# A change to a kernel

A Trainium2 kernel in raw Bass. Each change is traced through the code before it is run; then its result is given, and at the end why.

## The inputs

From the reference program:

~~~python
D_MODEL = 1024
BATCH = 1
SEQ = 512
DEPTH = 2
MIX_WIDTH = D_MODEL
GDN_HEADS = 4
GDN_DK = D_MODEL // 8
GDN_DV = D_MODEL // 8
GDN_CONV = 4
GDN_CHUNK = 64
GDN_QK = GDN_HEADS * GDN_DK
GDN_V = GDN_HEADS * GDN_DV
SC_WIDTH = D_MODEL // 4
SC_CONV = 3
DIFF_HEADS = 4
DIFF_DV = D_MODEL // 16
DIFF_DQK = DIFF_DV // 2
DIFF_QK = DIFF_HEADS * 2 * DIFF_DQK
DIFF_V = DIFF_HEADS * DIFF_DV
ATTN_BLOCK = 128
REL_BUCKETS = 32
REL_MAX_DIST = 128
PEER_HEADS = 8
PEER_KEYS = 128
PEER_EXPERTS = PEER_KEYS * PEER_KEYS
PEER_TOPK = 16
PEER_DKEY = D_MODEL // 4
PEER_BLOCK = 128
EPS = 1e-6
IN_SPLITS = (GDN_QK, GDN_QK, GDN_V, GDN_V, GDN_HEADS, GDN_HEADS,
             SC_WIDTH, SC_WIDTH, SC_WIDTH,
             DIFF_QK, DIFF_QK, DIFF_V)
IN_WIDTH = 2 * GDN_QK + 2 * GDN_V + 2 * GDN_HEADS + 3 * SC_WIDTH + 2 * DIFF_QK + DIFF_V
kernel_name = 'hybrid_gdn_shortconv_diffattn_peer'
_drawn_inputs = setup_inputs
def setup_inputs(seed: int = 0) -> dict:
    key = jax.random.key(seed)
    ks = jax.random.split(key, 20)
    f32 = jnp.float32
    def nrm(k, shape, scale):
        return jax.random.normal(k, shape, f32) * scale
    dt = jnp.exp(jax.random.uniform(ks[6], (DEPTH, GDN_HEADS), f32, math.log(1e-3), math.log(1e-1)))
    return {
        'x': nrm(ks[0], (BATCH, SEQ, D_MODEL), 1.0),
        'rel_bias': nrm(ks[1], (REL_BUCKETS, DIFF_HEADS), 0.5),
        'attn_norm': 1.0 + nrm(ks[2], (DEPTH, D_MODEL), 0.02),
        'w_in': nrm(ks[3], (DEPTH, D_MODEL, IN_WIDTH), D_MODEL ** -0.5),
        'gdn_conv': nrm(ks[4], (DEPTH, GDN_CONV, 2 * GDN_QK + GDN_V), GDN_CONV ** -0.5),
        'gdn_a_log': jnp.log(jax.random.uniform(ks[5], (DEPTH, GDN_HEADS), f32, 1.0, 16.0)),
        'gdn_dt_bias': dt + jnp.log(-jnp.expm1(-dt)),
        'gdn_out_norm': 1.0 + nrm(ks[7], (DEPTH, GDN_DV), 0.02),
        'sc_conv': nrm(ks[8], (DEPTH, SC_CONV, SC_WIDTH), SC_CONV ** -0.5),
        'diff_q_norm': 1.0 + nrm(ks[9], (DEPTH, DIFF_DQK), 0.02),
        'diff_k_norm': 1.0 + nrm(ks[10], (DEPTH, DIFF_DQK), 0.02),
        'diff_lambda': nrm(ks[11], (DEPTH, 4, DIFF_DQK), 0.1),
        'diff_subln': 1.0 + nrm(ks[12], (DEPTH, DIFF_DV), 0.02),
        'w_out': nrm(ks[13], (DEPTH, MIX_WIDTH, D_MODEL), MIX_WIDTH ** -0.5),
        'ffn_norm': 1.0 + nrm(ks[14], (DEPTH, D_MODEL), 0.02),
        'peer_wq': nrm(ks[15], (DEPTH, D_MODEL, PEER_HEADS * PEER_DKEY), D_MODEL ** -0.5),
        'peer_keys': nrm(ks[16], (DEPTH, PEER_HEADS, 2, PEER_KEYS, PEER_DKEY // 2), (PEER_DKEY // 2) ** -0.5),
        'peer_u': nrm(ks[17], (DEPTH, PEER_EXPERTS, D_MODEL), D_MODEL ** -0.5),
        'peer_v': nrm(ks[18], (DEPTH, PEER_EXPERTS, D_MODEL), 0.25),
    }
def setup_inputs(seed=0):
    import zlib
    import numpy as np
    out = dict(_drawn_inputs(seed))
    spreads = {}
    factors = {'gdn_out_norm': 3.085, 'diff_q_norm': 3.234, 'diff_k_norm': 3.213, 'diff_subln': 3.407}
    for name, (base, spread) in spreads.items():
        noise = np.random.default_rng([zlib.crc32(name.encode()), seed]).standard_normal(out[name].shape)
        drawn = base * np.exp(spread * noise) if base else spread * noise
        out[name] = jnp.asarray(drawn.astype(out[name].dtype))
    for name, factor in factors.items():
        out[name] = (out[name] * factor).astype(out[name].dtype)
    return out
~~~

## The kernel

This version passes the check below. Parts that the changes do not touch are left out, as marked.

~~~python
import math
from contextlib import ExitStack
import concourse.bass as bass
import numpy as np
from concourse import mybir
P = 128
D = 1024
SEQ = 512
DEPTH = 2
TILES = SEQ // P
PAIRS = DEPTH * TILES
KC = D // P
EPS = 1e-6
GH = 4
TAPS = 4
SC_TAPS = 3
IN_W = 3592
C_Z, C_B, C_A, C_SC, C_DQ, C_DV = 1536, 2048, 2052, 2056, 2824, 3336
BLK = IN_W // 8
BUCKETS = 32
MASK_ROW = BUCKETS
ROWS_OH = 64
MASKED = -1e30
GW = 1024
STRIP = 896
EXPERTS = 16384
TOPK = 16
PH = 8
K = PH * TOPK
UNIT = 4
HALF = K // 2
NV = HALF // UNIT
EARLY = 4
SLOTS = 16
LEVELS = 7
WSLOTS = 4
W_ITEMS = 28
PG, PA, P_CW, P_SW, P_ON, P_QG, P_SUB, P_NA, P_DT, P_LAM, P_OFF = 0, 1024, 1032, 1080, 1086, 1214, 1278, 1342, 1346, 1350, 1351
P_W = 1352
PROJ = {"solo": (["nT0", "nT1"] + [f"pj{b}" for b in range(4)], [f"pj{b}" for b in range(4, 8)]),
        "lead": (["nT0", "nT1", "kT0", "kT1"] + [f"{n}{b}" for b in range(4) for n in ("pj", "pk")], [f"{n}{b}" for b in range(4, 8) for n in ("pj", "pk")]),
        "follow": ([], [])}
MIXERS = (["sT0", "sT1", "gcum", "grow"]
          + ["cN0", "cN1", "cN2", "qhT", "khT", "kbT", "kk", "qk", "qgT", "X0"]
          + [f"{n}{m}" for m in range(1, LEVELS - 1) for n in ("X", "D", "DT")] + ["dT", "X6", "DT6"]
          + ["wT", "vn", "oo", "sn", "lg00", "lg01", "yT"]
          + [n for h in range(1, 4) for n in (f"lg{h}0", f"lg{h}1", f"aT{h-1}", f"pv{h-1}")] + ["aT3", "pv3", "zT"]
          + ["op0", "op1", "mT0", "mT1"] + [f"wq{i}" for i in range(4)] + [f"qT{i}" for i in range(4)] + [f"sc{i}" for i in range(4)])
SELECT = "sc:G r0:V r1:V r2:CV r3:V r5:V r9:V r11:V r13:V r15:V r17:V r20:V r21:V"
PLAN = {
    "solo": "n0:LVVVVVVVVVVVV n1:UUU pj0:UUUUUU pj1:UUUUUU pj2:UUUUUU pj3:UUUUUU xT:U pj4:UUUU pj5:UUUU pj6:UUUU pj7:UUUUUUUUU conv:U cN:U kbT:U X0:U "
            "L1:UUU L2:UU L3:UU L4:UU L5:UU L6:G vn:CS sn:HV y:V at1:UUUUUV at2:UUUUUV at3:UUUUUV pv3:UUUUUV op0:UUUUUUUUU op1:UUUUUU nm:U "
            "wq0:UUUUUUU wq1:UUUUUUUV wq2:UUUUUUU wq3:UUUUUUUV " + SELECT,
    "lead": "n0:L n1:UUUUUUUU pj0:UUUUUUU pj1:UUUUUUUV pj2:UUUUUUU pj3:UUUUUUUV xT:U pj4:UUUU pj5:UUUUV pj6:UUUUV pj7:UUUUUUUUU conv:V "
            "cN:UV kbT:UV X0:V L1:UUUV L2:UV L3:UV L4:UGV L5:U L6:UUS vn:UUUUUC sn:HV y:V at1:UUUUUV at2:UUUUUV at3:UUUUUV pv3:UUUUU op0:UUUUUUUU op1:UUUUUV nm:U "
            "wq0:UUUUUU wq1:UUUUUV wq2:UUUUU wq3:UUUUV " + SELECT,
    "follow": "n0:LUUUUUUV pj0:UUUU pj1:UUUU pj2:UUUU pj3:UUUU xT:UUV pj4:UU pj5:UUV pj6:UU pj7:UUV conv:UUV cN:UUV kbT:UUV "
              "X0:UUV L1:UUUV L2:UU L3:UUV L4:UU L5:UUV L6:UUU vn:UUUUUUU sn:UUUV y:GSH at1:CUUUU at2:UUUUUVV at3:UUUUUVV pv3:UUUUUVV op0:UUUUUUUUUV op1:UUUUUU nm:UU "
              "wq0:UUUUUUU wq1:UUUUUUU wq2:UUUUUUU wq3:UUUUUUUV " + SELECT,
    None: "end:L" + "UUUUUV" * 12 + "UUUUGUUUUSHUUUUC" + "UUUUV" * 14 + "GVVC" + "V" * NV}
def sequence(plan, first=False):
    out, row, n = [], 0, dict.fromkeys("ULHGCS", 0)
    n["V"] = EARLY
    for part in plan.split():
        where, kinds = part.split(":")
        for kind in kinds:
            if not (first and kind == "V" and n["V"] < NV):
                out.append((where, kind, n[kind], row))
                row += {"U": 1, "V": UNIT}.get(kind, 0)
            n[kind] += 1
    assert n["U"] == K and n["V"] in (2 * NV + EARLY, 3 * NV) and [n[k] for k in "LHGCS"] == [1, 1, 2, 2, 1] and row % SLOTS == 0
    return out
def rows_of(seq):
    return [(kind, n) for _, kind, n, _ in seq for _ in range({"U": 1, "V": UNIT}.get(kind, 0))]
ORDER = {**{m: sequence(PLAN[m]) for m in PLAN}, "first": sequence(PLAN["solo"], True)}
LAST = rows_of(ORDER["solo"])[-SLOTS:]
assert all(rows_of(ORDER[m])[-SLOTS:] == LAST for m in ("first", "lead", "follow"))
QUARTER = P // UNIT
WBUFS = 4
AHEAD = 2
BANKS = 4
TAIL_PRODUCTS = {**{f"op{b}": 16 + 2 * b for b in range(2)}, **{f"wq{b}": 20 + 2 * b for b in range(4)}}
PRODUCTS = {"solo": {**{f"pj{b}": 2 * b for b in range(8)}, **TAIL_PRODUCTS}, "lead": {**{f"pk{b}": 2 * b for b in range(8)}, **TAIL_PRODUCTS},
            "follow": TAIL_PRODUCTS}
FIRST_ITEM = {"solo": 0, "lead": 0, "follow": 16}
BANK, FULL = {}, {}
# ... lines 87 to 90 left out
def build(nc, x, rel_bias, attn_norm, w_in, gdn_conv, gdn_a_log, gdn_dt_bias, gdn_out_norm, sc_conv, diff_q_norm,
# ... lines 92 to 94 left out
    ALU = mybir.AluOpType
    ACT = mybir.ActivationFunctionType
    AX = mybir.AxisListType.X
    ctx = ExitStack()
    with ctx:
        def sb(name, cols, dt=f32):
            return ctx.enter_context(nc.sbuf_tensor(name, [P, cols], dt))
        def sem(name):
            return ctx.enter_context(nc.semaphore(name))
# ... lines 104 to 110 left out
        proj, projB = sb("proj", IN_W), sb("projB", IN_W)
        par = sb("par", P_W)
        state = sb("state", GH * P)
        strip = sb("strip", 4 * STRIP)
# ... lines 115 to 130 left out
        work = [ctx.enter_context(nc.psum_tensor(f"work{b}", [P, 512], f32)) for b in range(BANKS)]
        accs = ctx.enter_context(nc.psum_tensor("accs", [P, D], f32))
        n2U = ctx.enter_context(nc.psum_tensor("n2U", [P, D], f32))
# ... lines 134 to 144 left out
            def __init__(self, sets, always=()):
                self.sets, self.always = sets, always
            def __getitem__(self, key):
                return self.always[key] if key in self.always else self.sets[cur[0]][key]
        S = Turn([{n: sem(f"{n}_{p}") for n in late_names} for p in range(2)], {n: sem(n) for n in step_names})
        full = Turn([[sem(f"bank_full{b}_{p}") for b in range(BANKS)] for p in range(2)])
        free = Turn([[sem(f"bank_free{b}_{p}") for b in range(BANKS)] for p in range(2)])
        TURN = {"solo": 0, "lead": 0, "follow": 1, None: 0}
        def turn(a, first):
            cur[0] = 1 if first else TURN[a]
        def stale():
            p = 1 - cur[0]
            return list(S.always.values()) + list(S.sets[p].values()) + full.sets[p] + free.sets[p]
# ... lines 158 to 168 left out
        def v3(ap, b, c):
            return ap.rearrange("p (b c) -> p b c", b=b, c=c)
        def rep(ap, axis, n):
            s = list(ap.shape)
            return ap.unsqueeze(axis).to_broadcast(s[:axis] + [n] + s[axis:])
        def layer(j):
            return j // TILES
        def cut(ap, size, i):
            return ap[:, bass.ds(i * size, size)]
        conv_x, conv_y, sT, xs, tapv = ar[:, 0:1572], ar[:, 1572:3108], ar[:, 3108:3876], ar[:, 3876:4136], ar[:, 4136:5672]
        sq, kb, qhT, khT, kbT, qgT = ar[:, 0:1024], ar[:, 1024:1536], ar[:, 1536:2048], ar[:, 2048:2560], ar[:, 2560:3072], ar[:, 3072:3584]
# ... lines 180 to 185 left out
        win, lgs, aTs, qTa, dsq = ar[:, 0:2048], ar[:, 2048:4096], ar[:, 4096:5120], n2A[:, 0:256], n2A[:, 256:768]
        od, odsq = proj[:, 0:256], proj[:, 256:512]
# ... lines 188 to 195 left out
        lmax, lneg, lsum, lrec = small[:, 108:116], small[:, 116:124], small[:, 124:132], small[:, 132:140]
        lcoef, ccur, gsum = small[:, 140:144], small[:, 144:145], small[:, 146:154]
# ... lines 198 to 203 left out
        def wslot(i, n):
            s = (i % WSLOTS) * 2048
            return wring[:, s:s + 4 * n].rearrange("p (k n) -> p k n", k=4)
        def schedule(eng, step):
            step(0, "solo", False)
            step(1, "solo", True, True)
            with eng.Fori(2, PAIRS - 1, 2) as t:
                step(t, "lead", True)
                step(t + 1, "follow", True)
            step(PAIRS, None, True)
        def items_before(t, mode):
            if mode == "solo":
                return W_ITEMS * t
            both = 2 * W_ITEMS - FIRST_ITEM["follow"]
            return both // 2 * (t - int(mode == "follow")) + (2 * W_ITEMS - both) + (W_ITEMS if mode == "follow" else 0)
        mode = ["solo"]
        def raw():
            return projB if mode[0] == "follow" else proj
        def par_of(l):
            return (par[:], par1)[l]
        def order(a, first):
            return ORDER["first" if first else a]
        def units_v(t, q):
            return 2 * NV * (t - 1) + q - NV
        def halves(ap, c):
            return ap[:, HALF * c:HALF * c + HALF].rearrange("p (j q) -> p q j", q=UNIT)
        def quarter(i):
            return slice(QUARTER * i, QUARTER * i + QUARTER)
        def columns(c, o):
            return slice(HALF * c + NV * o, HALF * c + NV * o + NV)
        def row_count(t, row, first):
            return 16 * (row // SLOTS + 1 + (0 if first else 2 * K // SLOTS * (t - 1) - UNIT * (NV - EARLY) // SLOTS))
        def unit_of(q):
            return (q - NV) % (2 * NV)
        block = ctx.enter_context(nc.Block())
        @block.sync
        def _(sp):
            h3, x3 = hbuf[:].rearrange("p (t d) -> p t d", t=TILES), x[0].rearrange("(t p) d -> p t d", p=P)
            sp.dma_start(h3[:, 0:1], x3[:, 0:1]).then_inc(pro_load, 16)
            sp.dma_start(par[:, PA:PA + KC], attn_norm[0].rearrange("(k p) -> p k", p=P), allow_slow_non_contiguous=True).then_inc(pro_gain, 16)
            sp.dma_start(bucket_of[0:ROWS_OH], bucket_onehot).then_inc(pro_bias, 16)
            sp.dma_start(bias_of[0:BUCKETS], rel_bias).then_inc(pro_bias, 16)
# ... lines 246 to 288 left out
        def _(pool):
            n = [0]
            def link(ins):
                n[0] += 1
                ins.then_inc(pro_pool, 1)
                pool.wait_ge(pro_pool, n[0])
# ... lines 295 to 338 left out
            def gather(table, idx, row):
                s = row % SLOTS
                nc.gpsimd.indirect_dma_start(ring[:, s * D:(s + 1) * D], None, table, bass.IndirectOffsetOnAxis(ap=idx, axis=0)).then_inc(row_in[s], 16)
            def step(t, a, gathered, first=False):
                if not gathered:
# ... lines 344 to 362 left out
        def _(act):
            now = [0]
            def filled(name):
                b, o = BANK[mode[0]][name]
                if name in PRODUCTS[mode[0]]:
                    act.wait_ge(w_used, items_before(now[0], mode[0]) + PRODUCTS[mode[0]][name] - FIRST_ITEM[mode[0]] + 2)
                else:
                    act.wait_ge(full[b], FULL[mode[0]][name])
                return work[b]
            def empty(name, dst, cols, scale=None, src=None):
                w = filled(name)
                s = w[:, 0:cols] if src is None else src(w)
                kw = {} if scale is None else {"scale": scale}
                nc.scalar.activation(dst, s, ACT.Copy, **kw).then_inc(free[BANK[mode[0]][name][0]], 1)
            def got(name, dst):
                empty(name, dst, 512)
            def got_normed(name, dst, i):
                w = filled(name)
                for k in range(4):
                    ins = nc.scalar.activation(dst[:, P * k:P * k + P], w[:, P * k:P * k + P], ACT.Copy, scale=par[:, PA + 4 * i + k:PA + 4 * i + k + 1])
                ins.then_inc(free[BANK[mode[0]][name][0]], 1)
            roots = [0]
            def root(n):
                roots[0] += 1
                act.wait_ge(S["var_ready"], roots[0])
                nc.scalar.activation(sd[:, 0:n], var[:, 0:n], ACT.Sqrt).then_inc(S["sd_ready"], 1)
            def coef_blocks(t, first, q):
                if not (first and q < NV + WBUFS):
                    act.wait_ge(usedV, units_v(t, q + 1 - WBUFS))
                if q % NV == 0:
                    act.wait_ge(S["coef_ready"], q // NV)
                for r in range(UNIT):
                    d, kk = UNIT * (q % WBUFS) + r, UNIT * unit_of(q) + r
                    nc.scalar.activation(wv[:, d * QUARTER:(d + 1) * QUARTER], stack[:], ACT.Copy, scale=coefR[:, kk:kk + 1]).then_inc(blocks_ready, 1)
            def blocks_to(t, first, q):
                for i in range(q if q % NV == 0 else q + AHEAD, min(q + AHEAD, q // NV * NV + NV - 1) + 1):
                    coef_blocks(t, first, i)
            def stage_a(j, mix, u):
# ... lines 401 to 419 left out
                def proj_out(b):
                    mix(f"pj{b}")
                    if follow:
                        return
                    empty(f"pj{b}", proj[:, b * BLK:(b + 1) * BLK], BLK)
                    if lead:
                        empty(f"pk{b}", projB[:, b * BLK:(b + 1) * BLK], BLK)
                for b in range(4):
                    proj_out(b)
                for i in range(3):
                    empty(f"xT{i}", v3(conv_x, 12, 131)[:, 4 * i:4 * i + 4, 3:131], 512, src=lambda w: v3(w[:], 4, P))
                mix("xT")
                proj_out(4)
# ... lines 433 to 443 left out
                got("sT0", sT[:, 0:512])
                empty("sT1", sT[:, 512:768], 256)
                mix("conv")
                empty("gcum", small[:, 84:92], 8)
                act.wait_ge(S["gc_ready"], 1)
                nc.scalar.activation(eg, gc, ACT.Exp).then_inc(S["eg_ready"], 1)
# ... lines 450 to 453 left out
                for i in range(3):
                    got(f"cN{i}", proj[:, 512 * i:512 * i + 512])
                mix("cN")
                root(8)
                mix("kbT")
                got("qhT", qhT)
                got("khT", khT)
                got("kbT", kbT)
                got("qgT", qgT)
                mix("X0")
                for m in range(1, LEVELS):
                    mix(f"L{m}")
                    if m == 3:
                        root(16)
                    if m == LEVELS - 1:
                        w = filled("dT")
                        jj = j % TILES
                        nc.scalar.activation(qTa, w[:, 0:256], ACT.Copy)
                        kdst = v3(keyT[:], 2, SEQ)[:, :, bass.ds(jj * P, P)]
                        nc.scalar.activation(kdst, v3(w[:, 256:512], 2, P), ACT.Copy).then_inc(free[BANK[mode[0]]["dT"][0]], 1)
                        nc.scalar.activation(vcache[:, bass.ds(jj * 256, 256)], raw()[:, C_DV:C_DV + 256], ACT.Copy).then_inc(S["kv_stored"], 1)
                    got(f"X{m}", xm)
                empty("wT", nwT, 512, scale=-1.0)
                got("vn", vnew)
                got("oo", osb)
                mix("vn")
                mix("sn")
                root(4)
                if not u:
                    act.wait_ge(pro_strip, 64)
                for h in range(4):
                    o = h * STRIP + 384
                    jj = j % TILES
                    nc.scalar.activation(win[:, 512 * h:512 * h + 512], strip[:, bass.ds(o - 128 * jj, 512)], ACT.Copy).then_inc(S["window_ready"], 1)
                got("yT", nT[:, 0:512])
                mix("y")
                for h in range(4):
                    for m in range(2):
                        act.wait_ge(S["lg_ready"], 2 * h + m + 1)
                        o = ((h % 2) * 2 + m) * 512
                        nc.scalar.activation(lgs[:, o:o + 512], lgs[:, o:o + 512], ACT.Exp, bias=lneg[:, 2 * h + m:2 * h + m + 1],
                                             accum_out=lsum[:, 2 * h + m:2 * h + m + 1]).then_inc(S["exp_ready"], 1)
                    if h:
                        mix(f"at{h}")
                        got(f"aT{h-1}", aTs[:, 512 * ((h - 1) % 2):512 * ((h - 1) % 2) + 512])
                        empty(f"pv{h-1}", od[:, 64 * (h - 1):64 * h], 64)
                got("aT3", aTs[:, 512:1024])
                empty("pv3", od[:, 192:256], 64)
                mix("pv3")
                root(4)
                empty("zT", nT[:, 768:1024], 256)
                mix("op0")
                mix("op1")
                act.wait_ge(S["lg_ready"], 8)
                if not u:
                    act.wait_ge(pro_scr, 16 * 7)
                act.dma_start(keysT, keys_scr[bass.ds(layer(j), 1)].rearrange("o p n -> p (o n)")).then_inc(S["keys_loaded"], 16)
                mix("nm")
                act.wait_ge(S["h_copied"], {"solo": 2, "lead": 3, "follow": 1}[mode[0]])
                nc.scalar.activation(junk, n2A[:], ACT.Square, accum_out=ssq[:, 0:1]).then_inc(S["ssq_ready"], 1)
                root(1)
                for i in range(2):
                    got(f"mT{i}", nT[:, 512 * i:512 * i + 512])
# ... lines 517 to 526 left out
                if follow:
                    act.wait_ge(S["normed"], 1)
                    act.dma_start(par[:], par_scr[1:2].rearrange("o p n -> p (o n)")).then_inc(S["par_loaded"], 16)
                for c in range(2):
                    for i in range(8):
# ... lines 532 to 537 left out
            def by_quarter(dst, src, c):
                for q in range(UNIT):
                    for o in range(UNIT):
                        ins = nc.scalar.activation(halves(dst, c)[quarter(o), q, :], src[quarter(q), columns(c, o)], ACT.Copy)
                return ins
            def row_numbers(t, first, c):
                if c and not first:
                    act.wait_ge(usedV, units_v(t, NV))
                act.wait_ge(idx_ready, 2 * t - 1 + c)
                by_quarter(idxR[:], idxU, c).then_inc(idxR_ready, 1)
            def coefs(c):
                act.wait_ge(S["gated"], c + 1)
                by_quarter(coefR[:], hid, c).then_inc(S["coef_ready"], 1)
            def gelu(t, c):
                act.wait_ge(usedU, K * (t - 1) + HALF * (c + 1))
                h = hid[:, HALF * c:HALF * c + HALF]
                nc.scalar.activation(h, h, ACT.Gelu).then_inc(S["gelu_ready"], 1)
            def finish(t, a):
                if a == "follow":
                    act.wait_ge(S["par_loaded"], 16)
                act.drain().then_inc(act_end, 1)
                act.wait_ge(step_go, t + 1)
                act.sem_inc(met, 1)
            def exps():
                act.wait_ge(pro_misc, 16 * 17)
                for l in range(DEPTH):
                    na = par_of(l)[:, P_NA:P_NA + 4]
                    nc.scalar.activation(na, na, ACT.Exp).then_inc(pro_exp, 1)
                act.wait_ge(pro_lam, 1)
                nc.scalar.activation(small[:, 0:4], small[:, 0:4], ACT.Exp).then_inc(pro_exp, 1)
            def strips_out():
                for i in range(8):
                    act.wait_ge(pro_pe, i + 1)
                    nc.scalar.activation(keys_out[:, 512 * i:512 * i + 512], idle[i % 4], ACT.Copy).then_inc(pro_act, 1)
            def keys_back(i0):
                act.wait_ge(pro_strip, 64)
                for i in range(i0, i0 + 4):
                    act.wait_ge(pro_pe, 9 + i)
                    nc.scalar.activation(keys_out[:, 512 * i:512 * i + 512], idle[i % 4], ACT.Copy).then_inc(pro_keyT, 1)
            def prepare(name):
                if name == "pj2":
                    exps()
                if name == "conv":
                    strips_out()
                if name in ("at1", "at2"):
                    keys_back(4 * int(name[2]) - 4)
# ... lines 584 to 589 left out
                def mix(name):
                    if not gathered:
                        prepare(name)
                    for where, kind, n, _ in order(a, first):
                        if gathered and where == name and kind == "V":
                            blocks_to(t, first, n)
                        if gathered and where == name and kind == "G":
                            gelu(t, n)
                        if gathered and where == name and kind in "LH":
                            row_numbers(t, first, "LH".index(kind))
                        if gathered and where == name and kind == "C":
                            coefs(n)
# ... lines 602 to 608 left out
        def _(pe):
            def fill(name):
                b, o = BANK[mode[0]][name]
                if o > 1:
                    pe.wait_ge(free[b], o - 1)
                return work[b]
            def filled(name, ins):
                ins.then_inc(full[BANK[mode[0]][name][0]], 1)
            def out_of(name):
                b, o = BANK[mode[0]][name]
                pe.wait_ge(free[b], o)
            def flip(name, blocks, cols=P):
                w = fill(name)
                for i, s in enumerate(blocks):
                    ins = nc.tensor.transpose(w[:, i * P:(i + 1) * P], s, ident[:])
                filled(name, ins)
            def blocks(ap, n):
                return [ap[:, i * P:(i + 1) * P] for i in range(n)]
            def heads(name, pairs):
                w = fill(name)
                for i, (l, r) in enumerate(pairs):
                    ins = nc.tensor.matmul(w[:, i * P:(i + 1) * P], l, r, start=True, stop=True)
                filled(name, ins)
            def rows_v(t, first, q, row):
                if q == NV and not first:
                    pe.wait_ge(S["acc_read"], 1)
                pe.wait_ge(blocks_ready, UNIT * units_v(t, q + 1))
                for r in range(UNIT):
                    pe.wait_ge(row_in[(row + r) % SLOTS], row_count(t, row + r, first))
                for c in range(2):
                    for r in range(UNIT):
                        d, s = UNIT * (q % WBUFS) + r, (row + r) % SLOTS
                        ins = nc.tensor.matmul(acc[c][quarter(r), :], wv[:, d * QUARTER:(d + 1) * QUARTER], ring[:, s * D + 512 * c:s * D + 512 * c + 512],
                                               start=(unit_of(q) == 0), stop=(unit_of(q) == 2 * NV - 1))
                ins.then_inc(usedV, 1)
# ... lines 644 to 656 left out
            def stage_a(j, mix):
# ... lines 658 to 694 left out
                for i in range(3):
                    flip(f"cN{i}", blocks(conv_y[:, 512 * i:512 * i + 512], 4))
                mix("cN")
                pe.wait_ge(S["qk_scaled"], 1)
                flip("qhT", blocks(qn, 4))
                flip("khT", blocks(kn, 4))
                pe.wait_ge(S["kb_ready"], 1)
                flip("kbT", blocks(kb, 4))
                mix("kbT")
                for n in ("qhT", "khT", "kbT"):
                    out_of(n)
                heads("kk", [(khT[:, h * P:(h + 1) * P], kbT[:, h * P:(h + 1) * P]) for h in range(GH)])
                heads("qk", [(khT[:, h * P:(h + 1) * P], qhT[:, h * P:(h + 1) * P]) for h in range(GH)])
                pe.wait_ge(S["qg_ready"], 1)
                flip("qgT", blocks(qn, 4))
                pe.wait_ge(S["mx_ready"], 1)
                heads("X0", [(mxa[:, h * P:(h + 1) * P], ident[:]) for h in range(GH)])
                mix("X0")
                for m in range(1, LEVELS):
                    mx = (mxa, mxb)[m % 2]
# ... lines 715 to 717 left out
                    pe.wait_ge(S["mx_ready"], m + 1)
                    out_of(f"D{m-1}" if m > 1 else "X0")
                    heads(f"X{m}", [(mx[:, h * P:(h + 1) * P], tm[:, h * P:(h + 1) * P]) for h in range(GH)])
                    mix(f"L{m}")
                    out_of(f"X{m}")
                    if m == 1:
                        pe.wait_ge(S["TT_ready"], 1)
                    else:
                        out_of(f"DT{m-1}")
                    if m < LEVELS - 1:
                        heads(f"D{m}", [(ttm[:, h * P:(h + 1) * P], xm[:, h * P:(h + 1) * P]) for h in range(GH)])
                    heads(f"DT{m}", [(xm[:, h * P:(h + 1) * P], ttm[:, h * P:(h + 1) * P]) for h in range(GH)])
                out_of(f"DT{LEVELS-1}")
                pe.wait_ge(S["kd_ready"], 1)
                heads("wT", [(kb[:, h * P:(h + 1) * P], ttm[:, h * P:(h + 1) * P]) for h in range(GH)])
                out_of("wT")
                out_of("qgT")
                w = fill("vn")
                for h in range(GH):
                    s = slice(h * P, (h + 1) * P)
                    nc.tensor.matmul(w[:, s], ttm[:, s], vb[:, s], start=True, stop=False)
                    ins = nc.tensor.matmul(w[:, s], nwT[:, s], state[:, s], start=False, stop=True)
                filled("vn", ins)
                mix("vn")
                out_of("vn")
                pe.wait_ge(S["at_ready"], 1)
                w = fill("oo")
                for h in range(GH):
                    s = slice(h * P, (h + 1) * P)
                    nc.tensor.matmul(w[:, s], qgT[:, s], state[:, s], start=True, stop=False)
                    ins = nc.tensor.matmul(w[:, s], et[:, s], vnew[:, s], start=False, stop=True)
                filled("oo", ins)
                heads("sn", [(kn[:, h * P:(h + 1) * P], vnew[:, h * P:(h + 1) * P]) for h in range(GH)])
                mix("sn")
                out_of("dT")
                pe.wait_ge(S["kv_stored"], 1)
                def logits(h):
                    for m in range(2):
                        name = f"lg{h}{m}"
                        w = fill(name)
                        b, o = h // 2, 32 * (2 * (h % 2) + m)
                        filled(name, nc.tensor.matmul(w[:], qTa[o:o + 32, b * P:(b + 1) * P], keyT[o:o + 32, b * SEQ:(b + 1) * SEQ], start=True, stop=True))
                def values(h):
                    pe.wait_ge(S["attn_ready"], h + 1)
                    lg = lgs[:, (h % 2) * 1024:(h % 2) * 1024 + 512]
                    flip(f"aT{h}", blocks(lg, 4))
                    out_of(f"aT{h}")
                    w = fill(f"pv{h}")
                    for kt in range(TILES):
                        ins = nc.tensor.matmul(w[:, 0:64], aTs[:, 512 * (h % 2) + kt * P:512 * (h % 2) + (kt + 1) * P],
                                               vcache[:, kt * 256 + 64 * h:kt * 256 + 64 * h + 64], start=(kt == 0), stop=(kt == 3))
                    filled(f"pv{h}", ins)
                logits(0)
                pe.wait_ge(S["y_ready"], 1)
                flip("yT", blocks(osb, 4))
                mix("y")
                for h in range(1, 4):
                    logits(h)
                    mix(f"at{h}")
                    values(h - 1)
                values(3)
                mix("pv3")
                pe.wait_ge(S["yd_ready"], 1)
                flip("zT", blocks(od, 2))
                out_of("yT")
                out_of("zT")
                pe.wait_ge(S["ysc_ready"], 1)
                for i in range(2):
                    product(j, (f"op{i}",), 16 + 2 * i, 512)
                    mix(f"op{i}")
                mix("nm")
                pe.wait_ge(S["normed"], {"solo": 2, "lead": 3, "follow": 1}[mode[0]])
                for i in range(2):
# ... lines 791 to 807 left out
            def tap_columns():
                pe.wait_ge(pro_misc, 16 * 17)
                for b in range(12):
                    nc.tensor.transpose(accs[:, b * 8:(b + 1) * 8], taps[0:8, b * P:(b + 1) * P], ident[0:8, 0:8])
                for b in range(2):
                    ins = nc.tensor.transpose(accs[:, 128 + b * 8:134 + b * 8], sctaps[0:6, b * P:(b + 1) * P], ident[0:6, 0:6])
                ins.then_inc(pro_taps, 1)
            def bias_strips():
                pe.wait_ge(pro_dve, 1)
                pe.wait_ge(pro_done, 1)
                for h in range(4):
                    for q in range(2):
                        i = 2 * h + q
                        if i >= 4:
                            pe.wait_ge(pro_act, i - 3)
                        nc.tensor.matmul(idle[i % 4], bias_wide[0:ROWS_OH, h * P:(h + 1) * P], bucket_of[0:ROWS_OH, 512 * q:512 * q + 512],
                                         start=True, stop=True).then_inc(pro_pe, 1)
            def key_columns(i0):
                pe.wait_ge(pro_key, 16)
                for i in range(i0, i0 + 4):
                    pe.wait_ge(pro_act, min(8, i + 5))
                    if i >= 4:
                        pe.wait_ge(pro_keyT, i - 3)
                    for a in range(4):
                        b = 4 * i + a
                        ins = nc.tensor.transpose(idle[i % 4][:, a * P:(a + 1) * P], keys_in[:, b * P:(b + 1) * P], ident[:])
                    ins.then_inc(pro_pe, 1)
            def prepare(name):
                if name == "pj2":
                    tap_columns()
                if name == "conv":
                    bias_strips()
                if name in ("at1", "at2"):
                    key_columns(4 * int(name[2]) - 4)
# ... lines 842 to 848 left out
                def mix(name):
                    if not gathered:
                        prepare(name)
                    for where, kind, n, row in order(a, first):
                        if gathered and where == name and kind == "V":
                            rows_v(t, first, n, row)
# ... lines 855 to 863 left out
        def _(dve):
            count = {}
            V = nc.vector
            def link(ins, signal="dve_chain"):
                if isinstance(signal, str):
                    count[signal] = count.get(signal, 0) + 1
                    signal = (S[signal], count[signal])
                ins.then_inc(signal[0], 1)
                dve.wait_ge(*signal)
            def filled(name, j=None):
                b, o = BANK[mode[0]][name]
                if name in PRODUCTS[mode[0]]:
                    dve.wait_ge(w_used, items_before(j, mode[0]) + PRODUCTS[mode[0]][name] - FIRST_ITEM[mode[0]] + 2)
                else:
                    dve.wait_ge(full[b], FULL[mode[0]][name])
                return work[b], (free[b], o)
            def emptied(name):
                b, o = BANK[mode[0]][name]
                dve.wait_ge(free[b], o)
            roots = [0]
            def root(n, width):
                V.tensor_scalar(var[:, 0:n], ssq[:, 0:n], 1.0 / width, EPS, ALU.mult, ALU.add).then_inc(S["var_ready"], 1)
                roots[0] += 1
                dve.wait_ge(S["sd_ready"], roots[0])
                link(V.reciprocal(rstd[:, 0:n], sd[:, 0:n]))
            def squares(tmp, ap, n, w):
                link(V.tensor_tensor(tmp, ap, ap, ALU.mult))
                link(V.tensor_reduce(ssq[:, 0:n], v3(tmp, n, w), AX, ALU.add))
            def dot(t, first, kk, row):
                s = row % SLOTS
                dve.wait_ge(row_in[s], row_count(t, row, first))
                rw = ring[:, s * D:(s + 1) * D]
                V.tensor_tensor_reduce(out=rw, in0=rw, in1=n2U[:], scale=1.0, scalar=0.0, op0=ALU.mult, op1=ALU.add,
                                       accum_out=hid[:, kk:kk + 1]).then_inc(usedU, 1)
# ... lines 898 to 915 left out
            def stage_a(j, mix, u, first):
# ... lines 917 to 925 left out
                if not follow:
                    dve.wait_ge(S["ssq_ready"], 1)
                    root(1, D)
                    V.tensor_scalar(proj[:, 0:1024], proj[:, 0:1024], rstd[:, 0:1], None, ALU.mult).then_inc(S["normed"], 1)
                if lead:
                    link(V.tensor_copy(n2A[:], cut(hbuf, D, (j + 1) % TILES)), "h_copied")
                    dve.wait_ge(S["ssq_ready"], 2)
                    root(1, D)
                    V.tensor_scalar(n2A[:], n2A[:], rstd[:, 0:1], None, ALU.mult).then_inc(S["normed"], 1)
                mix("n1")
                for b in range(4):
# ... lines 937 to 940 left out
                def tap(t):
                    link(V.tensor_tensor(t3, x3[:, :, t:t + P], rep(cw[:, :, t], 2, P), ALU.mult))
                    link(V.tensor_tensor(y3, y3, t3, ALU.add), "conv_done" if t == TAPS - 1 else "dve_chain")
# ... lines 944 to 980 left out
                link(V.tensor_tensor(v3(et, 4, P), v3(w[:], 4, P), rep(gc, 2, P), ALU.subtract), fr)
                link(V.tensor_scalar(et, et, 0.0, None, ALU.min), "et_arg")
                mix("cN")
                emptied("cN0")
                emptied("cN1")
                qk = proj[:, 0:1024]
                squares(sq, qk, 8, P)
                root(8, 1.0)
                link(V.tensor_scalar(rstd[:, 0:4], rstd[:, 0:4], P ** -0.5, None, ALU.mult))
                link(V.tensor_tensor(v3(qk, 8, P), v3(qk, 8, P), rep(rstd[:, 0:8], 2, P), ALU.mult), "qk_scaled")
                dve.wait_ge(S["gb_sig"], 1)
                link(V.tensor_tensor(v3(kb, 4, P), v3(kn, 4, P), rep(beta, 2, P), ALU.mult), "kb_ready")
                emptied("cN2")
                link(V.tensor_tensor(v3(vb, 4, P), v3(vb, 4, P), rep(beta, 2, P), ALU.mult))
                mix("kbT")
                dve.wait_ge(S["eg_ready"], 3)
                filled("qhT")
                link(V.tensor_tensor(v3(qn, 4, P), v3(qn, 4, P), rep(eg, 2, P), ALU.mult), "qg_ready")
                filled("kbT")
                link(V.tensor_tensor(v3(kb, 4, P), v3(kb, 4, P), rep(eg, 2, P), ALU.mult))
                link(V.tensor_tensor(v3(kn, 4, P), v3(kn, 4, P), rep(ed, 2, P), ALU.mult), "kd_ready")
# ... lines 1002 to 1007 left out
                def level(m):
                    link(V.scalar_tensor_tensor(out=v3((mxa, mxb)[m % 2], 4, P), in0=rep(depth[:], 1, 4), scalar=m + 1.0, in1=v3(lt, 4, P),
                                                op0=ALU.is_equal, op1=ALU.mult), "mx_ready")
                level(0)
                level(1)
                mix("X0")
                w, fr = filled("X0")
                link(V.tensor_tensor(v3(tm, 4, P), rep(ident[:], 1, 4), v3(w[:], 4, P), ALU.subtract), fr)
                filled("qgT")
                link(V.tensor_tensor(v3(ttm, 4, P), rep(ident[:], 1, 4), v3(mxa, 4, P), ALU.subtract), "TT_ready")
                dqk = raw()[:, C_DQ:C_DQ + 512]
                for m in range(1, LEVELS):
# ... lines 1020 to 1024 left out
                    if m == 3:
                        root(16, 32)
                        link(V.tensor_tensor(v3(dqk, 16, 32), v3(dqk, 16, 32), rep(rstd[:, 0:16], 2, 32), ALU.mult))
                        d4 = dqk.rearrange("p (a b c) -> p a b c", a=2, b=8)
                        link(V.tensor_tensor(d4, d4, rep(v3(par[:, P_QG:P_QG + 64], 2, 32), 2, 8), ALU.mult), "dqk_ready")
                    if m < LEVELS - 1:
                        w, fr = filled(f"D{m}")
                        link(V.tensor_tensor(tm, tm, w[:], ALU.subtract), fr)
                    w, fr = filled(f"DT{m}")
                    link(V.tensor_tensor(ttm, ttm, w[:], ALU.subtract), fr)
                mix("vn")
                w, fr = filled("sn")
                link(V.tensor_tensor(v3(state[:], 4, P), v3(state[:], 4, P), rep(egl, 2, P), ALU.mult))
                link(V.tensor_tensor(state[:], state[:], w[:], ALU.add), fr)
                link(V.tensor_scalar(state[:], state[:], ccur, None, ALU.mult))
                mix("sn")
                emptied("oo")
                squares(dsq, osb, 4, P)
                root(4, P)
                link(V.tensor_tensor(v3(osb, 4, P), v3(osb, 4, P), rep(rstd[:, 0:4], 2, P), ALU.mult))
                link(V.tensor_tensor(v3(osb, 4, P), v3(osb, 4, P), rep(par[:, P_ON:P_ON + P], 1, 4), ALU.mult))
                dve.wait_ge(S["z_silu"], 1)
                link(V.tensor_tensor(osb, osb, raw()[:, C_Z:C_Z + 512], ALU.mult), "y_ready")
                mix("y")
                def logits(h):
                    dve.wait_ge(S["window_ready"], 4)
                    if h >= 2:
                        filled(f"aT{h-2}")
                    for m in range(2):
                        w, fr = filled(f"lg{h}{m}")
                        i = 2 * h + m
                        o = ((h % 2) * 2 + m) * 512
                        link(V.tensor_tensor_reduce(out=lgs[:, o:o + 512], in0=w[:], in1=win[:, 512 * h:512 * h + 512], scale=1.0, scalar=-3e38,
                                                    op0=ALU.add, op1=ALU.max, accum_out=lmax[:, i:i + 1]), fr)
                        link(V.tensor_scalar(lneg[:, i:i + 1], lmax[:, i:i + 1], -1.0, None, ALU.mult), "lg_ready")
                def attend(h):
                    dve.wait_ge(S["exp_ready"], 2 * h + 2)
                    o = (h % 2) * 1024
                    link(V.reciprocal(lrec[:, 2 * h:2 * h + 2], lsum[:, 2 * h:2 * h + 2]))
                    link(V.tensor_scalar(lcoef[:, h:h + 1], lrec[:, 2 * h + 1:2 * h + 2], par[:, P_LAM:P_LAM + 1], None, ALU.mult))
                    link(V.tensor_scalar(lgs[:, o:o + 512], lgs[:, o:o + 512], lrec[:, 2 * h:2 * h + 1], None, ALU.mult))
                    link(V.scalar_tensor_tensor(out=lgs[:, o:o + 512], in0=lgs[:, o + 512:o + 1024], scalar=lcoef[:, h:h + 1], in1=lgs[:, o:o + 512],
                                                op0=ALU.mult, op1=ALU.add), "attn_ready")
                logits(0)
                for h in range(1, 4):
                    logits(h)
                    mix(f"at{h}")
                    attend(h - 1)
                attend(3)
                mix("pv3")
                for h in range(4):
                    emptied(f"pv{h}")
                squares(odsq, od, 4, 64)
                root(4, 64)
                link(V.tensor_tensor(v3(od, 4, 64), v3(od, 4, 64), rep(rstd[:, 0:4], 2, 64), ALU.mult))
                link(V.tensor_tensor(v3(od, 4, 64), v3(od, 4, 64), rep(par[:, P_SUB:P_SUB + 64], 1, 4), ALU.mult), "yd_ready")
                for i in range(2):
                    mix(f"op{i}")
# ... lines 1083 to 1085 left out
                link(V.tensor_copy(n2A[:], cut(hbuf, D, jj)), "h_copied")
                mix("nm")
                dve.wait_ge(S["ssq_ready"], {"solo": 2, "lead": 3, "follow": 1}[mode[0]])
                root(1, D)
                link(V.scalar_tensor_tensor(out=n2A[:], in0=n2A[:], scalar=rstd[:, 0:1], in1=par[:, PG:PG + D],
                                            op0=ALU.mult, op1=ALU.mult), "normed")
                for i in range(4):
# ... lines 1093 to 1096 left out
            def select(c, mix):
                def part(ap, n):
                    return ap[:, n * c:n * c + n]
# ... lines 1100 to 1118 left out
                for half, e in ((0, ea), (1, eb)):
                    if half == 0:
                        link(V.tensor_scalar(px, ps, 4, None, ALU.logical_shift_right))
                    else:
                        link(V.tensor_scalar(px, ps, 15, None, ALU.bitwise_and))
                    link(V.tensor_copy(pf, px))
                    link(V.tensor_tensor(v3(oh, HALF, TOPK), rep(pf, 2, TOPK), rep(iota16[:], 1, HALF), ALU.is_equal))
# ... lines 1126 to 1128 left out
                link(V.scalar_tensor_tensor(out=ea, in0=ea, scalar=float(P), in1=eb, op0=ALU.mult, op1=ALU.add))
                V.tensor_scalar(part(idxU[:], HALF), ea, coff, None, ALU.add).then_inc(idx_ready, 1)
                dve.wait_ge(S["gates_exp"], c + 1)
                link(V.tensor_reduce(gs, b3, AX, ALU.add))
# ... lines 1133 to 1135 left out
            def sums_in(t, q):
                dve.wait_ge(usedV, units_v(t, q))
                hh = cut(hbuf, D, (t - 2) % TILES if q == NV else TILES - 1)
                link(V.tensor_tensor(hh, hh, accs[:], ALU.add), "acc_read")
            def gated_by(c):
                dve.wait_ge(S["gelu_ready"], c + 1)
                h = slice(HALF * c, HALF * c + HALF)
                link(V.tensor_tensor(hid[:, h], hid[:, h], gateU[:, h], ALU.mult), "gated")
            def meet(t, first=False):
                dve.drain().then_inc(dve_drained, 1)
                dve.wait_ge(dve_drained, t + 2)
                dve.wait_ge(act_end, t + 2)
                dve.wait_ge(pe_end, t + 2)
                dve.sem_inc(met, 1)
                dve.sem_inc(step_go, 1)
# ... lines 1151 to 1155 left out
                def mix(name):
                    if not gathered and name == "n1":
                        prepare()
                    if not gathered and name == "nm":
                        dve.wait_ge(pro_ffn, 32)
                        dve.wait_ge(pro_rest, 16)
                    for where, kind, n, row in order(a, first):
                        if not gathered or where != name:
                            continue
                        if kind == "U":
                            dot(t, first, n, row)
                        if kind == "S" and not first:
                            sums_in(t, NV)
                        if kind == "C":
                            gated_by(n)
                        if kind == "S" and not a:
                            dve.sem_inc(out_ready, 1)
# ... lines 1173 to 1181 left out
            def plink(ins):
                n[0] += 1
                ins.then_inc(pro_chain, 1)
                dve.wait_ge(pro_chain, n[0])
# ... lines 1186 to 1231 left out
_INS = ["x", "rel_bias", "attn_norm", "w_in", "gdn_conv", "gdn_a_log", "gdn_dt_bias", "gdn_out_norm", "sc_conv", "diff_q_norm",
        "diff_k_norm", "diff_lambda", "diff_subln", "w_out", "ffn_norm", "peer_wq", "peer_keys", "peer_u", "peer_v"]
def _bucket_onehot():
    half = BUCKETS // 2
    d = SEQ - 1 - np.arange(GW)
    n = np.maximum(d, 0)
    large = half + (np.log(np.maximum(n, half).astype(np.float32) / np.float32(half)) / np.float32(math.log(128 / half))
                    * np.float32(BUCKETS - half)).astype(np.int32)
    bucket = np.where(n < half, n, np.minimum(large, BUCKETS - 1))
    bucket = np.where(d >= 0, bucket, MASK_ROW)
    oh = np.zeros((ROWS_OH, GW), np.float32)
    oh[bucket, np.arange(GW)] = 1.0
    return oh
def kernel(**inputs):
# ... lines 1246 to 1251 left out
    for name in _INS + ["bucket_onehot"]:
        a = _np.ascontiguousarray(inputs[name] if name in inputs else _bucket_onehot())
        arrays[f"in_{name}"] = a
        args.append(nc.dram_tensor(f"in_{name}", a.shape, _mybir.dt.from_np(a.dtype), kind="ExternalInput").ap())
    args.append(nc.dram_tensor("out_0", (1, SEQ, D), _mybir.dt.float32, kind="ExternalOutput").ap())
    args.append(nc.dram_tensor("strip_scr", (4, P, GW), _mybir.dt.float32).ap())
    args.append(nc.dram_tensor("keys_scr", (DEPTH, P, 2048), _mybir.dt.float32).ap())
    args.append(nc.dram_tensor("par_scr", (DEPTH, P, P_W), _mybir.dt.float32).ap())
    args.append(nc.dram_tensor("proj_scr", (P, IN_W), _mybir.dt.float32).ap())
# ... lines 1261 to 1264 left out
~~~

## The check

Each version is built for the chip and then run in the instruction-level simulator with its race detector on. The run must end, and the outputs must be finite and agree with the reference within bounds. A version can fail by a data race, a semaphore race, a deadlock, NaN or inf, wrong values, a read of memory that it has not written, or a refusal by the build. The simulator fills memory that was never written with NaN and refuses most reads of bytes that still belong to an earlier tile. The race detector takes semaphore waits and drains, with what follows from them, as order. Queue order serves between TensorE's matmuls and transposes, except in the row-tile case below; on another engine it does not order a compute instruction's write after an earlier compute instruction's read, whatever the distance. It also counts as data races, when nothing orders them, two engines on one PSUM bank and 32-partition quadrant, reads included; two matmuls from different row tiles of one tiling mode into one bank and quadrant; and two Pool instructions in which different Q7 cores both read or both write the same 16 partitions, the cores being counted from each operand's start partition. A wait on an engine's compute instruction covers its earlier compute instructions. Most reads of SBUF or PSUM bytes last written under another tensor's name are refused, padding included.

## Change 1, to the kernel above

~~~diff
--- before.py
+++ after.py
@@ -43,8 +43,8 @@
 MIXERS = (["sT0", "sT1", "gcum", "grow"]
           + ["cN0", "cN1", "cN2", "qhT", "khT", "kbT", "kk", "qk", "qgT", "X0"]
           + [f"{n}{m}" for m in range(1, LEVELS - 1) for n in ("X", "D", "DT")] + ["dT", "X6", "DT6"]
-          + ["wT", "vn", "oo", "sn", "lg00", "lg01", "yT"]
-          + [n for h in range(1, 4) for n in (f"lg{h}0", f"lg{h}1", f"aT{h-1}", f"pv{h-1}")] + ["aT3", "pv3", "zT"]
+          + ["wT", "vn", "oo", "sn", "lg00", "lg01", "yT", "lg10", "lg11"]
+          + [n for h in range(2) for n in (f"aT{h}", f"lg{h+2}0", f"lg{h+2}1", f"pv{h}")] + ["aT2", "pv2", "aT3", "pv3", "zT"]
           + ["op0", "op1", "mT0", "mT1"] + [f"wq{i}" for i in range(4)] + [f"qT{i}" for i in range(4)] + [f"sc{i}" for i in range(4)])
 SELECT = "sc:G r0:V r1:V r2:CV r3:V r5:V r9:V r11:V r13:V r15:V r17:V r20:V r21:V"
 PLAN = {
@@ -52,10 +52,10 @@
             "L1:UUU L2:UU L3:UU L4:UU L5:UU L6:G vn:CS sn:HV y:V at1:UUUUUV at2:UUUUUV at3:UUUUUV pv3:UUUUUV op0:UUUUUUUUU op1:UUUUUU nm:U "
             "wq0:UUUUUUU wq1:UUUUUUUV wq2:UUUUUUU wq3:UUUUUUUV " + SELECT,
     "lead": "n0:L n1:UUUUUUUU pj0:UUUUUUU pj1:UUUUUUUV pj2:UUUUUUU pj3:UUUUUUUV xT:U pj4:UUUU pj5:UUUUV pj6:UUUUV pj7:UUUUUUUUU conv:V "
-            "cN:UV kbT:UV X0:V L1:UUUV L2:UV L3:UV L4:UGV L5:U L6:UUS vn:UUUUUC sn:HV y:V at1:UUUUUV at2:UUUUUV at3:UUUUUV pv3:UUUUU op0:UUUUUUUU op1:UUUUUV nm:U "
+            "cN:UV kbT:UV X0:V L1:UUUV L2:UV L3:UV L4:UGV L5:U L6:UUS wT:C vn:UUUUUV sn:V y:V at1:UUUUUV at2:UUUUUV at3:UUUUU pv3:UUUUU op0:UUUUUUUUH op1:UUUUUV nm:U "
             "wq0:UUUUUU wq1:UUUUUV wq2:UUUUU wq3:UUUUV " + SELECT,
     "follow": "n0:LUUUUUUV pj0:UUUU pj1:UUUU pj2:UUUU pj3:UUUU xT:UUV pj4:UU pj5:UUV pj6:UU pj7:UUV conv:UUV cN:UUV kbT:UUV "
-              "X0:UUV L1:UUUV L2:UU L3:UUV L4:UU L5:UUV L6:UUU vn:UUUUUUU sn:UUUV y:GSH at1:CUUUU at2:UUUUUVV at3:UUUUUVV pv3:UUUUUVV op0:UUUUUUUUUV op1:UUUUUU nm:UU "
+              "X0:UUV L1:UUUV L2:UU L3:UUV L4:UU L5:UUV L6:UUU vn:UUUUUUU sn:UUUV y:GSC at1:UUUUVV at2:UUUUUVV at3:UUUUUVV pv3:UUUUU op0:UUUUUUUUUHV op1:UUUUUU nm:UU "
               "wq0:UUUUUUU wq1:UUUUUUU wq2:UUUUUUU wq3:UUUUUUUV " + SELECT,
     None: "end:L" + "UUUUUV" * 12 + "UUUUGUUUUSHUUUUC" + "UUUUV" * 14 + "GVVC" + "V" * NV}
 def sequence(plan, first=False):
@@ -473,12 +473,13 @@
                         nc.scalar.activation(kdst, v3(w[:, 256:512], 2, P), ACT.Copy).then_inc(free[BANK[mode[0]]["dT"][0]], 1)
                         nc.scalar.activation(vcache[:, bass.ds(jj * 256, 256)], raw()[:, C_DV:C_DV + 256], ACT.Copy).then_inc(S["kv_stored"], 1)
                     got(f"X{m}", xm)
+                mix("wT")
                 empty("wT", nwT, 512, scale=-1.0)
                 got("vn", vnew)
                 got("oo", osb)
                 mix("vn")
+                root(4)
                 mix("sn")
-                root(4)
                 if not u:
                     act.wait_ge(pro_strip, 64)
                 for h in range(4):
@@ -496,9 +497,9 @@
                     if h:
                         mix(f"at{h}")
                         got(f"aT{h-1}", aTs[:, 512 * ((h - 1) % 2):512 * ((h - 1) % 2) + 512])
-                        empty(f"pv{h-1}", od[:, 64 * (h - 1):64 * h], 64)
+                        empty(f"pv{h-1}", od[:, 64 * (h - 1):64 * h], 64, scale=lrec[:, 2 * h - 2:2 * h - 1])
                 got("aT3", aTs[:, 512:1024])
-                empty("pv3", od[:, 192:256], 64)
+                empty("pv3", od[:, 192:256], 64, scale=lrec[:, 6:7])
                 mix("pv3")
                 root(4)
                 empty("zT", nT[:, 768:1024], 256)
@@ -730,6 +731,7 @@
                 out_of(f"DT{LEVELS-1}")
                 pe.wait_ge(S["kd_ready"], 1)
                 heads("wT", [(kb[:, h * P:(h + 1) * P], ttm[:, h * P:(h + 1) * P]) for h in range(GH)])
+                mix("wT")
                 out_of("wT")
                 out_of("qgT")
                 w = fill("vn")
@@ -757,10 +759,11 @@
                         w = fill(name)
                         b, o = h // 2, 32 * (2 * (h % 2) + m)
                         filled(name, nc.tensor.matmul(w[:], qTa[o:o + 32, b * P:(b + 1) * P], keyT[o:o + 32, b * SEQ:(b + 1) * SEQ], start=True, stop=True))
-                def values(h):
+                def turned(h):
                     pe.wait_ge(S["attn_ready"], h + 1)
                     lg = lgs[:, (h % 2) * 1024:(h % 2) * 1024 + 512]
                     flip(f"aT{h}", blocks(lg, 4))
+                def values(h):
                     out_of(f"aT{h}")
                     w = fill(f"pv{h}")
                     for kt in range(TILES):
@@ -770,12 +773,15 @@
                 logits(0)
                 pe.wait_ge(S["y_ready"], 1)
                 flip("yT", blocks(osb, 4))
+                logits(1)
                 mix("y")
-                for h in range(1, 4):
-                    logits(h)
-                    mix(f"at{h}")
-                    values(h - 1)
-                values(3)
+                for h in range(4):
+                    turned(h)
+                    if h < 2:
+                        logits(h + 2)
+                    if h < 3:
+                        mix(f"at{h+1}")
+                    values(h)
                 mix("pv3")
                 pe.wait_ge(S["yd_ready"], 1)
                 flip("zT", blocks(od, 2))
@@ -1032,6 +1038,7 @@
                         link(V.tensor_tensor(tm, tm, w[:], ALU.subtract), fr)
                     w, fr = filled(f"DT{m}")
                     link(V.tensor_tensor(ttm, ttm, w[:], ALU.subtract), fr)
+                mix("wT")
                 mix("vn")
                 w, fr = filled("sn")
                 link(V.tensor_tensor(v3(state[:], 4, P), v3(state[:], 4, P), rep(egl, 2, P), ALU.mult))
@@ -1061,8 +1068,7 @@
                     dve.wait_ge(S["exp_ready"], 2 * h + 2)
                     o = (h % 2) * 1024
                     link(V.reciprocal(lrec[:, 2 * h:2 * h + 2], lsum[:, 2 * h:2 * h + 2]))
-                    link(V.tensor_scalar(lcoef[:, h:h + 1], lrec[:, 2 * h + 1:2 * h + 2], par[:, P_LAM:P_LAM + 1], None, ALU.mult))
-                    link(V.tensor_scalar(lgs[:, o:o + 512], lgs[:, o:o + 512], lrec[:, 2 * h:2 * h + 1], None, ALU.mult))
+                    link(V.tensor_scalar(lcoef[:, h:h + 1], lrec[:, 2 * h + 1:2 * h + 2], par[:, P_LAM:P_LAM + 1], lsum[:, 2 * h:2 * h + 1], ALU.mult, ALU.mult))
                     link(V.scalar_tensor_tensor(out=lgs[:, o:o + 512], in0=lgs[:, o + 512:o + 1024], scalar=lcoef[:, h:h + 1], in1=lgs[:, o:o + 512],
                                                 op0=ALU.mult, op1=ALU.add), "attn_ready")
                 logits(0)
~~~

### Trace

1. The diff, in order.
   - MIXERS: lg10/lg11 move ahead of aT0, and lg20/lg21 and lg30/lg31 move ahead of pv0 and pv1. This alters work-bank numbers.
   - PLAN lead: C goes from vn to a new place wT, a V is added at vn, H goes from sn to op0, and the V of at3 is dropped.
   - PLAN follow: C goes to y, the two V of pv3 move to at1, and H goes to op0.
   - ACT: `mix("wT")` is added, `root(4)` now precedes `mix("sn")`, and the pv copies take `scale=lrec`.
   - PE: `mix("wT")` is added, `values` is split into `turned` and `values`, and logits run one head ahead.
   - DVE: `mix("wT")` is added, the multiply of lgs by lrec is dropped, and lcoef takes lsum as a second scalar.

2. Does the new MIXERS order equal the order in which PE fills? PE runs lg00 lg01 yT lg10 lg11, then aT0 lg20 lg21 pv0, aT1 lg30 lg31 pv1, aT2 pv2, aT3 pv3, zT. The list reads the same, with 18 names before and 18 after. The lines that build BANK are left out; the following step assumes a rotation over four banks.

3. Bank waits, with lg00 on bank a: yT is on a+2, lg10 on a+3, lg11 on a, aT0 on a+1, lg20 on a+2, lg21 on a+3, pv0 on a.
   - lg11 needs lg00 emptied by DVE `logits(0)`, which follows DVE `mix("y")`. PE now stands before its own `mix("y")`. DVE in y (follow: S, C) needs usedV through q=15, which PE did in sn, and gelu from ACT. ACT needs only yT, issued before logits(1). It proceeds.
   - lg20 needs yT emptied by ACT, and lg21 needs lg10 emptied by DVE `logits(1)`, ahead of attend(0). pv0 needs lg11 and aT1 needs aT0, both emptied on the way.
   - The last ones, pv2 after lg30, aT3 after lg31, pv3 after pv1 and zT after aT2, all have readers that run earlier. No cycle here.

4. Can lgs or aTs be overwritten early? DVE `logits(2)` keeps `filled(f"aT{h-2}")`, so half 0 is rewritten only after the transpose of head 0. ACT writes aT2 into aTs half 0 after it has waited for pv0 full, and aT3 into half 1 after pv1. Ordered.

5. Is the arithmetic the same? Old: E1·r1 + E2·r2·lam. New: lcoef = r2·lam·s1, the tile is E1 + lcoef·E2, and the pv copy multiplies by r1 per query partition. Since r1·s1 = 1, the result matches. Column indices: pv{h-1} takes lrec column 2h-2, and pv3 takes 6. `tensor_scalar` has two [P,1] scalars, both from float32 tensors as far as printed; the Trainium skill (VectorE page) requires two such scalars to share a dtype. ACT's read of lrec comes after the full wait for pv, which follows attn_ready, which follows the linked reciprocal. Closed by that chain.

6. Do the counts of the plans hold? Lead V starts at q=4: pj1 4, pj3 5, pj5 6, pj6 7, conv 8, cN 9, kbT 10, X0 11, L1 12, L2 13, L3 14, L4 15, then vn 16, sn 17, y 18, at1 19, at2 20, op1 21, wq1 22, wq3 23, and SELECT 24..35. The end is 36 = 2*NV+EARLY. Follow: sn 15, at1 16,17, at2 18,19, at3 20,21, op0 22, wq3 23, and the same end. U counts are unchanged. The assertion on totals is met and the SELECT tail is common.

7. Lead, place wT. DVE C waits `gelu_ready` 1, given by ACT at L4. ACT C waits `gated` 1, which DVE issues after DT6. PE can issue DT6 because ACT emptied X6 before its `mix("wT")`. S sits in L6 before that. This passes.

8. Lead, place vn, where V q=16 is new. No plan had a V at vn before. The three engines stand there as follows.
   - PE: `filled("vn", ins)`, `mix("vn")`, `out_of("vn")`, then `w = fill("oo")` and its matmuls.
   - ACT: `got("vn", vnew)`, `got("oo", osb)`, `mix("vn")`.
   - So PE's mix comes before oo and ACT's comes after reading oo. Can PE pass rows_v(16) without ACT's mix?

9. PE waits `blocks_ready, UNIT * units_v(t, q + 1)`. For t=2, q=16: units_v(2,17) = 32·1 + 17 − 16 = 33, so the wait is for 132. How many blocks has ACT signalled by then?
   - In step 1, q=16 builds 16, 17, 18; each later q builds q+2, up to the end of its half. q=29 builds 31, and q=30 and 31 build none. q=32 builds 32, 33, 34, and q=35 builds 37, which is step 2's number 5. That is 22 units.
   - In step 2, q=4 builds 6, a middle q=10 builds 12, and q=13 builds 15. For q=14 the range is 16 to min(16,15)+1 = 16, empty; q=15 is empty likewise. That adds 10 units.
   - Total: 32 units, 128 increments. The look-ahead stops at the half's edge, so unit 16 is built only in ACT's call for q=16 itself, inside its `mix("vn")`.

10. Can ACT reach it? `got("oo")` waits either on full[b] at oo's own count or, for PRODUCTS, on w_used; oo is not in PRODUCTS. That count comes from `filled("oo", ins)` on PE, behind the blocked rows_v(16). PE holds at 132 against 128, and ACT holds for oo. No other printed instruction raises blocks_ready. The cycle is closed and independent of timing. The same V at sn would be harmless, since both engines mix there after oo is done and sn is issued.

11. The rest, briefly. Follow y: DVE S then C, and ACT G then C, before `at1` q=16; PE's acc_read and coef_ready are both available. H at op0 waits usedV through q=15, long passed, and comes before q=32 in r15. ACT's `root(4)` ahead of `mix("sn")` pairs with DVE's root(4), which follows DVE `mix("sn")`. In sn ACT would wait for sums from DVE dots (U), which DVE runs on gathers alone, and PE's q=15 in follow uses blocks built ahead. No second fault is evident there.

12. Weighing: the arithmetic, bank order and new lrec reads are closed. The lead plan's V at vn makes PE wait for blocks that ACT builds only after oo, which PE issues only after that wait. It is met in the first lead step, t=2, on every schedule, so the forecast is a hang.

Verdict before the run: it deadlocks (chance of passing: 3 in 100).

### Result

The version deadlocked.

~~~text
DeadlockException: Deadlock detected!
simulate(): machine quiescent with 9 timeline(s) still parked — deadlock:
  Core 0: PE waits for ACT, ACT waits for PE.
  The program has branches, so an instruction said to be still to come may never run.
  Core 0: PE is stuck at I-10000 (EventSemaphore, just before kernel.py:642): blocks_ready (Sem190) is 128 and must be >= 132. ACT I-6398 (Activation, kernel.py:396) adds 1 on each pass of its loop, and ACT is stuck in that loop at I-6609; 423 more instructions would add to it.
  Core 0: ACT is stuck at I-6609 (Activation, kernel.py:376): bank_full1_0 (Sem155) is 12 and must be >= 13. PE I-9322 (Matmult, kernel.py:624) adds 1 on each pass of its loop, and PE is stuck in that loop at I-10000; 18 more instructions would add to it.
  Core 0: DVE is stuck at I-14088 (TensorTensor, kernel.py:1044): bank_full2_0 (Sem156) is 12 and must be >= 13. PE I-9327 (Matmult, kernel.py:624) adds 1 on each pass of its loop, and PE is stuck in that loop at I-10000; 18 more instructions would add to it.
  Core 0: SP is stuck at I-15770 (FusedRegOps, just before kernel.py:275): w_used (Sem195) is 72 and must be >= 73. PE I-9360 (Matmult, kernel.py:653) adds 1 on each pass of its loop, and PE is stuck in that loop at I-10000; 39 more instructions would add to it.
  Core 0: 
~~~

## Trying a fix

Steps 8 to 10 found it: PE, at rows_v(16) in the lead plan's vn, has blocks_ready 128 of 132; ACT, in got("oo"), has bank_full1_0 12 of 13. The repair must let ACT build unit 16 first; sn is chosen because oo is issued before both mixes there.

~~~diff
--- before.py
+++ after.py
@@ -53,5 +53,5 @@
             "wq0:UUUUUUU wq1:UUUUUUUV wq2:UUUUUUU wq3:UUUUUUUV " + SELECT,
     "lead": "n0:L n1:UUUUUUUU pj0:UUUUUUU pj1:UUUUUUUV pj2:UUUUUUU pj3:UUUUUUUV xT:U pj4:UUUU pj5:UUUUV pj6:UUUUV pj7:UUUUUUUUU conv:V "
-            "cN:UV kbT:UV X0:V L1:UUUV L2:UV L3:UV L4:UGV L5:U L6:UUS wT:C vn:UUUUUV sn:V y:V at1:UUUUUV at2:UUUUUV at3:UUUUU pv3:UUUUU op0:UUUUUUUUH op1:UUUUUV nm:U "
+            "cN:UV kbT:UV X0:V L1:UUUV L2:UV L3:UV L4:UGV L5:U L6:UUS wT:C vn:UUUUU sn:VV y:V at1:UUUUUV at2:UUUUUV at3:UUUUU pv3:UUUUU op0:UUUUUUUUH op1:UUUUUV nm:U "
             "wq0:UUUUUU wq1:UUUUUV wq2:UUUUU wq3:UUUUV " + SELECT,
     "follow": "n0:LUUUUUUV pj0:UUUU pj1:UUUU pj2:UUUU pj3:UUUU xT:UUV pj4:UU pj5:UUV pj6:UU pj7:UUV conv:UUV cN:UUV kbT:UUV "
~~~

The V moves past no row-bearing letter, so row numbers, counts and gather order stay. At sn PE has issued oo and the sn product, so ACT passes got("oo") and root(4) and builds units 16 to 18; unit 19 needs only q=15 used. The remaining risk is a fault after this point in the lead or follow step, such as the logits run ahead or the new place of H; the printed waits show no cycle there, which outweighs it. Chance of passing: 84 in 100.

The patched version passed the check.

The pass confirms the cause and, in the simulator, the rest of the change; the patched version was not run on a chip. The patch cures the hang: at `sn`, oo no longer waits on unit 16. It gives up the change's new V at `vn`, with whatever that one placement could overlap there. ACT's `mix("vn")` still stands after `got("oo", osb)`, so q=16 or q=32 placed at `vn` would hang again.

## Why change 1 failed

The first unit of a half is built only at its own mixing place, so ACT must reach that place without needing anything that PE issues after it. In the earlier kernel no plan had a V at `vn`, which protected the same order. The rule comes from the code's waits and queue order. A chip would hang too: the Trainium skill on debugging hangs names unsatisfiable semaphore waits as a cause.

The trace in hindsight. The forecast was right, by the real cause, and steps 8 to 10 decided it. Three remarks are false or loose, without effect on the forecast. Step 1 says that lg10 and lg11 move ahead of aT0, but they stood ahead of it before; in `MIXERS` only lg20/lg21 and lg30/lg31 change places with pv0 and pv1. Step 11 speaks of PE's coef_ready, but it is ACT that waits on `coef_ready`, in `coef_blocks`. Step 11 also places ACT's wait for DVE's dots in `sn`: ACT's `mix("sn")` holds no such wait, but `root(4)` just before it does, since DVE raises `var_ready` only after its own `mix("sn")`, with three U in the follow plan. Those dots need nothing from ACT's `sn`, so no cycle follows. The bank numbers of step 3 rested on an assumed rotation over four banks, since the lines that build `BANK` are left out. The patched version's pass settles, for the simulator, the doubts about the new bank order, the `lrec` scale, the moved H and C, and `root(4)` before `mix("sn")`; it has no second fault that the check finds.

To carry over. When a plan entry moves, or a mixing call moves in one engine's code, compare where each engine calls that place relative to the banks they hand each other, and count which units the look-ahead has already built there; it stops at the half's edge and otherwise reaches two units on.
